# A change to a kernel

A Trainium2 kernel in raw Bass. Each change is traced through the code before it is run; then its result is given, and at the end why.

## The inputs

From the reference program:

~~~python
D_MODEL = 2048
BATCH = 1
SEQ = 256
DEPTH = 1
HEAD_DIM = 64
N_HEADS_SWA = 16
N_KV_SWA = 2
N_HEADS_FOX = 16
WINDOW = 128
BLOCK = 128
D_FF = 5632
CONV_WIDTH = 3
EPS = 1e-6
D_SWA = N_HEADS_SWA * HEAD_DIM
D_KV_SWA = N_KV_SWA * HEAD_DIM
D_FOX = N_HEADS_FOX * HEAD_DIM
D_MIX = D_SWA + D_FOX
D_IN = D_SWA + 2 * D_KV_SWA + 3 * D_FOX + N_HEADS_FOX
MIX_WIDTH = D_MODEL
HEAD_DIM_2 = 128
SB_HEADS = 8
SB_WIDTH = SB_HEADS * HEAD_DIM_2
SB_BLOCK = 128
GLA_HEADS = 4
GLA_HEAD_V = HEAD_DIM_2
GLA_HEAD_K = HEAD_DIM_2 // 2
GLA_WIDTH = GLA_HEADS * GLA_HEAD_V
GLA_KEY_WIDTH = GLA_HEADS * GLA_HEAD_K
GLA_GATE_RANK = 16
GLA_GATE_TAU = 16.0
GLA_CHUNK = 64
SGU_GROUPS = 4
SGU_WIDTH = MIX_WIDTH - SB_WIDTH - GLA_WIDTH
SGU_GROUP_DIM = SGU_WIDTH // SGU_GROUPS
SGU_CHUNK = 128
N_MIX_HEADS = MIX_WIDTH // HEAD_DIM_2
N_MEM = 256
XA_HEADS = 4
XA_HEAD_DIM = 128
XA_WIDTH = XA_HEADS * XA_HEAD_DIM
IN_WIDTH = sum(IN_SPLITS)
_drawn_inputs = setup_inputs
def setup_inputs(seed=0):
    out = dict(first_inputs(seed))
    for name, value in second_inputs(seed + 1).items():
        if name != "x":
            out[name + "_2"] = value
    return out
def setup_inputs(seed=0):
    import zlib
    import numpy as np
    out = dict(_drawn_inputs(seed))
    spreads = {}
    factors = {'conv_b': 3.208,
     'norm_mix_2': 5.144,
     'b_gla_gate_2': 7.893,
     'sgu_norm_2': 8.0,
     'b_sgu_2': 6.186,
     'out_norm_2': 8.0,
     'norm_xattn_2': 8.0,
     'norm_mem_2': 8.0,
     'final_norm_2': 2.76}
    for name, (base, spread) in spreads.items():
        noise = np.random.default_rng([zlib.crc32(name.encode()), seed]).standard_normal(out[name].shape)
        drawn = base * np.exp(spread * noise) if base else spread * noise
        out[name] = __import__('jax').numpy.asarray(drawn.astype(out[name].dtype))
    for name, factor in factors.items():
        out[name] = (out[name] * factor).astype(out[name].dtype)
    return out
~~~

## The kernel

This version passes the check below. Parts that the changes do not touch are left out, as marked.

~~~python
from contextlib import ExitStack
import concourse.bass as bass
from concourse import mybir
F32 = mybir.dt.float32
F32R = mybir.dt.float32r
BF16 = mybir.dt.bfloat16
I32 = mybir.dt.int32
ALU = mybir.AluOpType
ACT = mybir.ActivationFunctionType
AX = mybir.AxisListType.X
P = 128
S = 256
NB = S // P
D = 2048
# ... lines 15 to 17 left out
HD = 64
# ... lines 19 to 74 left out
def build(nc, A, out):
    with ExitStack() as ctx:
        def sem(name):
            return ctx.enter_context(nc.semaphore(name))
# ... lines 79 to 83 left out
        x_tok = keep("x_tok", [P, NB, D])
        raw = keep("raw", [P, SLOTS, PIECE + ROOM])
        w_hi = keep("w_hi", [P, SLOTS, PIECE + ROOM], F32R)
        w_lo = keep("w_lo", [P, SLOTS, PIECE + ROOM], F32R)
        ident = keep("ident", [P, P])
        tri = keep("tri", [P, P])
        ones = keep("ones", [P, P])
        gains = keep("gains", [P, GAIN_ROWS])
        (conv,) = region([("conv", [P, 4, 2 * FFT], F32)])
        (gate_up,) = region([("gate_up", [33, S], F32)])
        keep("conv_place", [P, 4, 2 * FFT])
        keep("fr_spacer", [P, 8])
        fr_raw = keep("fr_raw", [P, KC, 16])
        fr_both = keep("fr_both", [P, KC, 32], F32R)
        fr_hi, fr_lo = fr_both[:, :, 0:16], fr_both[:, :, 16:32]
        stat = keep("stat", [P, 4 * 64])
# ... lines 100 to 105 stand in the diff
        ffn_gain, y_tok = y_all[:, 0, :], (y_all[:, 3, :], y_all[:, 1, :])
        hold = ctx.enter_context(nc.sbuf_tensor("h_place", [P, 2 * KC * S], F32))
        (work, _, qaT, _, ka2, va, qbT, kbT, vb, eye2, eye_f, distm, foxm, probs, probsT, biased, sink, sink8,
         bf, fz, fm, fa, lf2, c8, cT2, gain_rows, conv_rows, junk, junk_d) = region([
             ("work", [P, NB, D], F32), ("sT_place", [P, D], F32), ("qaT", [P, 8, S], F32), ("ka_spacer", [P, S], F32),
             ("ka2", [P, 2, 2, S], F32), ("va", [P, NB, P], F32), ("qbT", [P, 8, S], F32), ("kbT", [P, 8, 2, S], F32),
             ("vb", [P, NB, 1024], F32), ("eye2", [P, NH], F32R), ("eye_f", [P, NH], F32), ("distm", [P, 384], F32), ("foxm", [P, 384], F32),
             ("probs", [P, 3, 384], F32), ("probsT", [P, 2, 384], F32), ("biased", [P, 2, 384], F32),
             ("sink", [P, NH], F32), ("sink8", [P, NH], F32), ("bf", [P, 16], F32), ("fz", [P, NB, 16], F32),
             ("fm", [P, NB, 16], F32), ("fa", [P, NB, 16], F32), ("lf2", [P, NB, P], F32), ("c8", [P, NB, 16], F32),
             ("cT2", [P, S], F32R), ("gain_rows", [GAIN_ROWS, P], F32), ("conv_rows", [2 * FFT, 4, P], F32),
             ("junk", [P, 2048], BF16), ("junk_d", [P, 2048], BF16)])
        k_dup = work[:, :, 0:256].rearrange("p b (v d n) -> p b v d n", v=2, d=2)
        _, sT_hi, sT_lo = region([("sT_after", [P, NB, D], F32), ("sT_hi", [P, 8, S], F32R), ("sT_lo", [P, 8, S], F32R)])
# ... lines 120 to 188 left out
        raw_loaded = [sem(f"raw_loaded{i}") for i in range(SLOTS)]
        hi_ready, lo_ready, mm_done = sem("hi_ready"), sem("lo_ready"), sem("mm_done")
        banks_free = sem("banks_free")
        x_loaded = [sem(f"x_loaded{i}") for i in range(4)]
        x_first = sem("x_first")
        f_loaded = [sem(f"f_loaded{i}") for i in range(4)]
        rows_loaded, consts_loaded = sem("rows_loaded"), sem("consts_loaded")
        conv_loaded, conv_T, conv_ready = sem("conv_loaded"), sem("conv_T"), sem("conv_ready")
        fr_loaded, fr_split_hi, fr_split_lo, fr_done = sem("fr_loaded"), sem("fr_split_hi"), sem("fr_split_lo"), sem("fr_done")
        ident_ready, pool_ready, dve_ready = sem("ident_ready"), sem("pool_ready"), sem("dve_ready")
        rows_T, tables_ready, first_row = sem("rows_T"), sem("tables_ready"), sem("first_row")
        k_T, lf_ready, lf_cleared = [sem(n) for n in ("k_T", "lf_ready", "lf_cleared")]
        squares, mean_ready, root_ready, rstd_ready, scaled = (
            sem("squares"), sem("mean_ready"), sem("root_ready"), sem("rstd_ready"), sem("scaled"))
        scaled_act = sem("scaled_act")
        tr_done, hiT_done, loT_done = sem("tr_done"), sem("hiT_done"), sem("loT_done")
        k_copied, k_cleared = sem("k_copied"), sem("k_cleared")
        f_z, f_abs, f_exp, f_ln, f_min, f_log, f_cum, f_c = [sem("f_" + n) for n in ("z", "abs", "exp", "ln", "min", "log", "cum", "c")]
        scores_done, biased_done, row_max, neg_max, exp_done, den_done, recip_done, probs_T, probsT_copied, pv_done, out_done = [
            sem(n) for n in ("scores_done", "biased_done", "row_max", "neg_max", "exp_done", "den_done", "recip_done",
                             "probs_T", "probsT_copied", "pv_done", "out_done")]
        gain_loaded, y_scaled, x_added = sem("gain_loaded"), sem("y_scaled"), sem("x_added")
        sq_first, mul_first, sums_ready = sem("sq_first"), sem("mul_first"), sem("sums_ready")
        up_scaled = sem("up_scaled")
        coef_ready, conv_tap2, conv_tap1, gelu_done, glu_done, g_hi_done, g_lo_done = [
            sem(n) for n in ("coef_ready", "conv_tap2", "conv_tap1", "gelu_done", "glu_done", "g_hi_done", "g_lo_done")]
        second_loaded, second_pool, second_dve = sem("second_loaded"), sem("second_pool"), sem("second_dve")
        r_one = sem("r_one")
        row_spread, row_ready = sem("row_spread"), sem("row_ready")
        swa_mean, swa_root, swa_rstd = sem("swa_mean"), sem("swa_root"), sem("swa_rstd")
        r_copied, gate_logits, ga_abs, ga_exp, ga_ln, ga_log, cum_done, b_ready = [
            sem(n) for n in ("r_copied", "gate_logits", "ga_abs", "ga_exp", "ga_ln", "ga_log", "cum_done", "b_ready")]
        cleared, rel_ready, decayed, qk_decayed, level_scores, level_added, gla_out, gla_copied = [
            sem(n) for n in ("cleared", "rel_ready", "decayed", "qk_decayed", "level_scores", "level_added", "gla_out", "gla_copied")]
        z_done, zs_done, zabs_done, zexp_done, zln_done, zmask_done, zmax_done, sp_done, spm_done, inc_done, t_done, a_done, so_done, so_copied = [
            sem(n) for n in ("z_done", "zs_done", "zabs_done", "zexp_done", "zln_done", "zmask_done", "zmax_done", "sp_done",
                             "spm_done", "inc_done", "t_done", "a_done", "so_done", "so_copied")]
        sgu_sq, sgu_mean, sgu_root, sgu_rstd, sgu_vn, sguT_done, sguT_ready, sgu_mixed, sgu_done = [
            sem(n) for n in ("sgu_sq", "sgu_mean", "sgu_root", "sgu_rstd", "sgu_vn", "sguT_done", "sguT_ready", "sgu_mixed", "sgu_done")]
        mem_loaded, hsq_done, hsum_done, hmean, hroot, hrstd, hscaled, hgated = [
            sem(n) for n in ("mem_loaded", "hsq_done", "hsum_done", "hmean", "hroot", "hrstd", "hscaled", "hgated")]
        xs_done, xmax_done, xneg_done, xexp_done, xrecip_done, xnorm_done, xpT_done, xpT_copied, xo_done, xo_hi, xo_lo = [
# ... lines 231 to 236 stand in the diff
            return stat[:, 4 * k:4 * k + n]
        def half_stat(half):
            return stat[:, 4:8].rearrange("p (b k) -> p b k", k=2)[:, :, half]
        def out_t(c):
            return (sT_hi[:, c, :], sT_lo[:, c, :]) if c < 8 else (hT_hi[:, c, :], hT_lo[:, c, :])
        def head_factor(b, c):
            return stat[:, 4 + 2 * b + c // 2:5 + 2 * b + c // 2]
        def wide(t, s, kcs, w, at=0):
            return t[:, s, at:at + kcs * w].rearrange("p (k n) -> p k n", k=kcs)
        def broadcast(ap, shape):
            return ap.unsqueeze(2).broadcast_to(shape)
        def x_bank(c, name="gla_qk"):
            pair = 2 - 2 * (GROUP[name][0] % 2)
            return bank[(4, 5, 6, 7, pair, pair + 1, 4, 5)[c // 2]][:, c % 2 * S:(c % 2 + 1) * S]
        def f_bank(c):
# ... lines 252 to 262 left out
        def _(sp):
            def load(src, row, kcs, col, w, u, i=None, step=0):
# ... lines 265 to 267 left out
                rows = src[row:row + kcs * P]
                cols = rows[:, col:col + w] if i is None or isinstance(col, int) else rows[:, bass.ds(col, w)]
# ... lines 270 to 277 left out
            def x_columns(lo, hi, done):
                sp.dma_start(x_tok[:, :, lo:hi], xr[:, :, lo:hi]).then_inc(done, 16)
# ... lines 280 to 300 left out
            for j in range(4):
                u = FIRST_PIECE[GROUP["kv_a"][0]] + j
                s = u % SLOTS
                rows = w_in[4 * j * P:4 * (j + 1) * P]
                sp.wait_ge(lo_ready, u - SLOTS + 1)
                dst = wide(raw, s, 4, KVF)
                sp.dma_start(dst[:, :, 0:256], rows[:, KA:KA + 256].rearrange("(k p) n -> p k n", p=P)).then_inc(raw_loaded[s], 16)
                sp.dma_start(dst[:, :, 256:KVF], rows[:, FB:FB + 16].rearrange("(k p) n -> p k n", p=P)).then_inc(f_loaded[j], 16)
# ... lines 309 to 353 left out
        def _(pool):
            pool.memset(ident[:, :], 0.0).then_inc(ident_ready, 1)
            pool.wait_ge(ident_ready, 1)
            pool.affine_select(out=ident[:, :], in_=ident[:, :], compare_op=ALU.not_equal, fill=1.0, base=0,
# ... lines 358 to 386 left out
            for c in range(2):
                for b in range(NB):
                    part = work[:, b, c * W:(c + 1) * W]
# ... lines 390 to 421 left out
        def _(act):
# ... lines 423 to 454 left out
            def phase(n):
                at = GAIN_AT[PHASES[n]]
                for c in range(KC):
                    if c % 2 == 0:
                        act.wait_ge(tr_done, (KC * n + c) // 2 + 1)
# ... lines 460 to 479 left out
            def first_chunks(q):
                at = GAIN_AT["pre_mix"]
                for c in range(4 * q, 4 * q + 4):
                    if c % 2 == 0:
                        act.wait_ge(tr_done, c // 2 + 1)
                    ins = act.activation(hT_hi[:, c, :], x_bank(c, "q_a"), ACT.Copy, scale=gains[:, at + c:at + c + 1])
                    if c % 2:
                        ins.then_inc(hiT_done, 1)
            def first_square(b, c):
# ... lines 489 to 492 left out
                square(x_tok[:, b, c * D // 2:(c + 1) * D // 2], part_sq[:, b, c:c + 1], squares, junk[:, 0:D // 2])
# ... lines 494 to 534 left out
            def out_squares(heads, b, col):
                act.wait_ge(out_done, heads.stop)
                square(work[:, b, HD * heads.start:HD * heads.stop], col, squares, junk[:, 0:HD * len(heads)])
# ... lines 538 to 580 left out
            def out_phase(chunks):
                at = GAIN_AT["grp"]
                for c in chunks:
                    if c % 2 == 0:
                        act.wait_ge(tr_done, (KC + c) // 2 + 1)
# ... lines 586 to 610 left out
            scale_part(work, work, 2, head_factor)
# ... lines 612 to 620 left out
            def x_squares(k, n):
                for b in range(NB):
                    for c in range(2):
                        act.wait_ge(x_added, n + 2 * b + c)
                        square(x_tok[:, b, c * D // 2:(c + 1) * D // 2], part_sq[:, b, c:c + 1], squares,
                               (junk if k == 3 else junk2)[:, 0:D // 2])
            act.wait_ge(squares, 12)
            for e, g in enumerate(GROUP["w_out_b"] + GROUP["w_out"]):
                group(g, take=lambda g=g, e=e: squares_out(g, 0, junk, e))
                act.wait_ge(banks_free, evacuated(g))
            root(3, 2, mean_ready, root_ready)
            def f_chunks(chunks):
                at = GAIN_AT["pre_ffn"]
                for c in chunks:
                    if c % 2 == 0:
                        act.wait_ge(tr_done, (2 * KC + c) // 2 + 1)
                    ins = act.activation(hT_hi[:, c, :], f_bank(c), ACT.Copy, scale=gains[:, at + c:at + c + 1])
                    if c % 2:
                        ins.then_inc(hiT_done, 1)
            def f_squares(c):
                for b in range(NB):
# ... lines 642 to 655 stand in the diff
                act.wait_ge(coef_ready, i + 1)
                act.wait_ge(up_scaled, 4 * i + 2 * e + 2)
                for ft in range(4):
                    ins = act.activation(cv[:, ft, :], bank[2 * (g % 2) + ft // 2][:, ft % 2 * S:(ft % 2 + 1) * S], ACT.Identity,
                                         bias=coef[:, e, 3, ft:ft + 1], scale=coef[:, e, 2, ft:ft + 1])
                ins.then_inc(conv_tap2, 1)
            def glu_hi(i):
                act.wait_ge(glu_done, i + 1)
                act.activation(g_hi[:, bass.ds(i * 4, 4), :], cv_val[:, :, :], ACT.Copy).then_inc(g_hi_done, 1)
            def up(i, last=None):
                group(GROUP["w_up"][0], i, 16, side=f_side if last is None else lambda j: glu_hi(last) if j == 2 else None)
                taps(0, i)
                def gelu(j):
                    if j == 1:
# ... lines 670 to 683 left out
                          take=lambda g=g, e=e, i=i: squares_out(g, i, junk2, 4 + e))
                    act.wait_ge(banks_free, evacuated(g) + i * 4)
            root(5, 4, mean_ready, root_ready)
            def x_chunks(chunks):
                at = GAIN_AT["norm_mix_2"]
                for c in chunks:
                    if c % 2 == 0:
                        act.wait_ge(tr_done, (3 * KC + c) // 2 + 1)
                    ins = act.activation(hT_hi[:, c, :], x_bank(c), ACT.Copy, scale=gains[:, at + c:at + c + 1])
                    if c % 2:
                        ins.then_inc(hiT_done, 1)
            def x_squares_of(c):
                for b in range(NB):
# ... lines 697 to 712 stand in the diff
            group(g)
            copy_out(gvv[:, 0, :], g, scale=st(5)[:, 0:1])
            def gate_logs():
                act.wait_ge(gate_logits, 1)
                act.activation(la[:, :, :].rearrange("p a b -> p (a b)"), bank[5][:, :], ACT.Abs).then_inc(ga_abs, 1)
                act.wait_ge(ga_abs, 1)
                act.activation(la[:, :, :], la[:, :, :], ACT.Exp, scale=-1.0).then_inc(ga_exp, 1)
                act.wait_ge(ga_exp, 1)
                act.activation(la[:, :, :], la[:, :, :], ACT.Ln, bias=1.0).then_inc(ga_ln, 1)
            def decay_sums():
                act.wait_ge(cum_done, 1)
                act.activation(bT[:, :, :].rearrange("p a b -> p (a b)"), bank[6][:, :], ACT.Copy, scale=1.0 / GATE_TAU).then_inc(b_ready, 1)
            def level(n):
# ... lines 726 to 806 left out
            def x_chunks(e):
                at = GAIN_AT["norm_xattn_2"]
                for c in range(4 * e, 4 * e + 4):
                    if c % 2 == 0:
                        act.wait_ge(tr_done, (6 * KC + c) // 2 + 1)
                    ins = act.activation(xT_hi[:, c, :], bank[4 + c // 2 % 4][:, c % 2 * S:(c % 2 + 1) * S], ACT.Copy,
                                         scale=gains[:, at + c:at + c + 1])
                    if c % 2:
                        ins.then_inc(hiT_done, 1)
            for e in range(4):
                g = GROUP["w_out2"][e]
                def x_columns(g=g, e=e):
                    for b in range(NB):
                        act.wait_ge(banks_free, evacuated(g) - 1 + b)
                        act.activation(junk2[:, b * W:(b + 1) * W], x_tok[:, b, e * W:(e + 1) * W], ACT.Square,
                                       accum_out=part_sq[:, b, e:e + 1]).then_inc(sq_first, 1)
                group(g, side=lambda j, e=e: x_chunks(e - 1) if e and j == 4 else None, take=x_columns)
                act.wait_ge(sq_first, 8 + 2 * (e + 1))
            def x_side(j):
                if j == 1:
                    x_chunks(3)
# ... lines 828 to 859 left out
            def last_square(e, b):
                act.wait_ge(banks_free, evacuated(GROUP["xo"][e]) - 1 + b)
                act.activation(junk2[:, b * W:(b + 1) * W], x_tok[:, b, e * W:(e + 1) * W], ACT.Square,
                               accum_out=part_sq[:, b, e:e + 1]).then_inc(sq_first, 1)
            def last_rows(b):
                act.wait_ge(rstd_ready, 9 + b)
                act.wait_ge(x_gained, 6)
                act.activation(mem_tok[:, b, 0:D // 2], x_tok[:, b, 0:D // 2], ACT.Copy, scale=st(16)[:, b:b + 1]).then_inc(out_act, 1)
# ... lines 868 to 881 left out
        def _(dve):
# ... lines 883 to 941 left out
            def first_chunks(q):
                at = GAIN_AT["pre_mix"]
                for c in range(4 * q, 4 * q + 4):
                    if c % 2 == 0:
                        dve.wait_ge(hiT_done, c // 2 + 1)
                    dve.scalar_tensor_tensor(out=hT_lo[:, c, :], in0=x_bank(c, "q_a"), scalar=gains[:, at + c:at + c + 1],
                                             in1=hT_hi[:, c, :].bitcast(F32), op0=ALU.mult, op1=ALU.subtract).then_inc(loT_done, 1)
            def rows_out(dst, g, b):
                dve.tensor_tensor(dst, out_of(g, b).rearrange("p (a n) -> p a n", n=S),
                                  x_row[:, :].unsqueeze(1).broadcast_to([P, 2, S]), ALU.mult).then_inc(banks_free, 1)
# ... lines 952 to 1007 left out
            def normalise(i):
                dve.wait_ge(pv_done, i + 1)
                dve.wait_ge(recip_done, i + 1)
                dve.tensor_tensor(work[:, :, i * HD:(i + 1) * HD], bank[7][:, 0:P].rearrange("p (b n) -> p b n", b=NB),
# ... lines 1012 to 1030 left out
            def first_rows(j):
                if j == 1:
                    dve.wait_ge(row_spread, 1)
                    dve.tensor_copy(x_row[:, :], bank[7][:, 0:S]).then_inc(row_ready, 1)
# ... lines 1035 to 1046 left out
            def second_queries(j):
                if j == 1:
# ... lines 1049 to 1052 left out
                    for half in range(2):
                        rows = slice(half * HD, (half + 1) * HD)
                        dve.tensor_copy(ka2[rows, :, half, :], bank[5][rows, :].rearrange("p (v n) -> p v n", v=2)).then_inc(k_copied, 1)
# ... lines 1056 to 1076 left out
            def k_halves(g, pair):
                dve.wait_ge(k_cleared, 2)
                for b in range(NB):
                    for half in range(2):
                        rows = slice(half * HD, (half + 1) * HD)
                        ins = dve.tensor_tensor(kbT[rows, pair + 2 * b:pair + 2 * b + 2, half, :],
                                                out_of(g, b)[rows, :].rearrange("p (a n) -> p a n", n=S),
                                                x_row[rows, :].unsqueeze(1).broadcast_to([HD, 2, S]), ALU.mult)
# ... lines 1085 to 1133 left out
            for b in range(NB):
                dve.tensor_scalar(work[:, b, 2 * W:3 * W], work[:, b, 2 * W:3 * W], head_factor(b, 2), None, ALU.mult).then_inc(scaled, 1)
# ... lines 1136 to 1146 left out
            for e, g in enumerate(GROUP["w_out_b"] + GROUP["w_out"]):
                group(g, take=lambda g=g, e=e: gained_out([work[:, b, :] for b in range(NB)], mix_gain, g, 0, e, e))
            def residual(n, k, src, m, done):
# ... lines 1150 to 1152 left out
                for b in range(NB):
                    for c in range(2):
                        cols = slice(c * D // 2, (c + 1) * D // 2)
                        dve.scalar_tensor_tensor(out=x_tok[:, b, cols], in0=src[:, b, cols], scalar=st(k)[:, b:b + 1],
                                                 in1=x_tok[:, b, cols], op0=ALU.mult, op1=ALU.add).then_inc(x_added, 1)
                dve.wait_ge(squares, done)
                total_squares(k + 1, 2)
            dve.wait_ge(banks_free, evacuated(GROUP["w_out"][-1]))
            total_squares(2)
            rstd(3, 2, 0, D)
            def onto_x_rows(c, blocks):
                cols = slice(c * D // 2, (c + 1) * D // 2)
                for b in blocks:
                    dve.scalar_tensor_tensor(out=x_tok[:, b, cols], in0=work[:, b, cols], scalar=st(2)[:, b:b + 1],
                                             in1=x_tok[:, b, cols], op0=ALU.mult, op1=ALU.add).then_inc(x_added, 1)
            def f_chunks(chunks):
                at = GAIN_AT["pre_ffn"]
                for c in chunks:
                    if c % 2 == 0:
                        dve.wait_ge(hiT_done, (2 * KC + c) // 2 + 1)
# ... lines 1173 to 1197 stand in the diff
                for b in range(NB):
                    o = bank[2 * (g % 2) + b][:, :].rearrange("p (a n) -> p a n", n=S)
                    dve.tensor_tensor(o, o, x_row[:, :].unsqueeze(1).broadcast_to([P, 2, S]), ALU.mult).then_inc(up_scaled, 1)
                dve.wait_ge(conv_tap2, 2 * i + e + 1)
                for tap in (1, 0):
                    back = 2 - tap
                    for ft in range(4):
                        ps = bank[2 * (g % 2) + ft // 2][:, ft % 2 * S:(ft % 2 + 1) * S]
                        ins = dve.scalar_tensor_tensor(out=cv[:, ft, back:S], in0=ps[:, 0:S - back], scalar=coef[:, e, tap, ft:ft + 1],
                                                       in1=cv[:, ft, back:S], op0=ALU.mult, op1=ALU.add)
                        if tap == 0 and ft % 2:
                            ins.then_inc(banks_free, 1)
                    if tap:
# ... lines 1211 to 1247 left out
            for i in range(2):
                for e in range(2):
                    g = GROUP["w_down"][e]
                    group(g, i, 48, side=last_glu if i + e == 0 else None,
                          take=lambda g=g, e=e, i=i: gained_out(y_tok, ffn_gain, g, i, 4 + e, e),
                          ahead=PLAN[g][1] - 1 if i + e == 2 else None, behind=1 if i + e == 0 else 0)
            dve.wait_ge(banks_free, evacuated(GROUP["w_down"][3]))
            total_squares(4)
            rstd(5, 4, 0, D)
            def onto_rows(c, blocks):
                cols = slice(c * D // 2, (c + 1) * D // 2)
                for b in blocks:
                    dve.scalar_tensor_tensor(out=x_tok[:, b, cols], in0=y_tok[b][:, cols], scalar=st(4)[:, b:b + 1],
                                             in1=x_tok[:, b, cols], op0=ALU.mult, op1=ALU.add).then_inc(x_added, 1)
            def x_chunks(chunks):
                at = GAIN_AT["norm_mix_2"]
                for c in chunks:
                    if c % 2 == 0:
                        dve.wait_ge(hiT_done, (3 * KC + c) // 2 + 1)
# ... lines 1267 to 1295 stand in the diff
                dve.wait_ge(second_dve, 1)
                dve.tensor_copy(lev[:, :], xor_s[:, :]).then_inc(second_dve, 1)
                dve.tensor_scalar(prod[:, 0:P], tri[:, :], -1024.0, 1024.0, ALU.mult, ALU.add).then_inc(second_dve, 1)
                dve.wait_ge(second_dve, 3)
                dve.tensor_tensor(lev[:, :], lev[:, :], prod[:, 0:P], ALU.add).then_inc(second_dve, 1)
                dve.wait_ge(second_dve, 4)
                for n in range(1, 8):
                    dve.tensor_scalar(levels[:, n - 1, :], lev[:, :], float(P >> n), None, ALU.is_ge).then_inc(second_dve, 1)
                dve.wait_ge(second_dve, 11)
                for n in range(1, 8):
                    dve.scalar_tensor_tensor(out=levels[:, n - 1, :], in0=lev[:, :], scalar=float(2 * (P >> n)), in1=levels[:, n - 1, :],
                                             op0=ALU.is_lt, op1=ALU.mult).then_inc(second_dve, 1)
                dve.tensor_scalar(levels[:, 7, :], lev[:, :], 1.0, None, ALU.is_lt).then_inc(second_dve, 1)
# ... lines 1309 to 1312 left out
            dve.scalar_tensor_tensor(out=gqk[:, 0, :, :], in0=out_of(g, 0).rearrange("p (a n) -> p a n", n=S), scalar=HD ** -0.5,
                                     in1=x_row[:, :].unsqueeze(1).broadcast_to([P, 2, S]), op0=ALU.mult, op1=ALU.mult
# ... lines 1315 to 1319 left out
            dve.tensor_tensor(rT[0:32, :], bank[4][0:32, 0:S], x_row[0:32, :], ALU.mult).then_inc(r_copied, 1)
# ... lines 1321 to 1495 left out
            def onto_x(g, i, step, col):
                for b in range(NB):
                    dst = x_tok[:, b, bass.ds(col, W)] if i is not None else x_tok[:, b, col:col + W]
                    dve.tensor_tensor(dst, out_of(g, b), dst, ALU.add).then_inc(banks_free, 1)
            def x_chunks(e):
                at = GAIN_AT["norm_xattn_2"]
                for c in range(4 * e, 4 * e + 4):
                    if c % 2 == 0:
                        dve.wait_ge(hiT_done, (6 * KC + c) // 2 + 1)
                    dve.scalar_tensor_tensor(out=xT_lo[:, c, :], in0=bank[4 + c // 2 % 4][:, c % 2 * S:(c % 2 + 1) * S],
                                             scalar=gains[:, at + c:at + c + 1], in1=xT_hi[:, c, :].bitcast(F32),
                                             op0=ALU.mult, op1=ALU.subtract).then_inc(loT_done, 1)
            for e in range(4):
                g = GROUP["w_out2"][e]
                group(g, side=lambda j, e=e: x_chunks(e - 1) if e and j == 4 else None,
                      take=lambda g=g, e=e: onto_x(g, None, 0, e * W))
            def x_side(j):
                if j == 1:
                    x_chunks(3)
# ... lines 1515 to 1554 left out
            for e in range(3):
# ... lines 1556 to 1564 left out
                for b in range(NB):
                    dve.wait_ge(sq_first, 16 + 2 * e + b + 1)
                    dve.tensor_tensor(x_tok[:, b, e * W:(e + 1) * W], x_tok[:, b, e * W:(e + 1) * W], out_gain[:, e * W:(e + 1) * W],
                                      ALU.mult).then_inc(x_gained, 1)
            def last_sum(b):
                g = GROUP["xo"][3]
                dst = x_tok[:, b, 3 * W:D]
# ... lines 1572 to 1582 left out
            def last_rows(b):
                dve.wait_ge(x_gained, 6)
                dve.tensor_scalar(mem_tok[:, b, 2 * W:3 * W], x_tok[:, b, 2 * W:3 * W], st(16)[:, b:b + 1], None, ALU.mult)
                dve.scalar_tensor_tensor(out=mem_tok[:, b, 3 * W:D], in0=x_tok[:, b, 3 * W:D], scalar=st(16)[:, b:b + 1],
# ... lines 1587 to 1596 left out
        def _(pe):
            def three(o, l_hi, l_lo, r_hi, r_lo, start, stop):
                pe.matmul(o, l_hi, r_hi, start=start, stop=False, skip_group_check=True)
                pe.matmul(o, l_hi, r_lo, start=False, stop=False, skip_group_check=True)
                return pe.matmul(o, l_lo, r_hi, start=False, stop=stop, skip_group_check=True)
# ... lines 1602 to 1631 left out
            def phase(n, src, done, done_act=None):
                g = READER[n]
                for q in range(KC // 2):
# ... lines 1635 to 1642 left out
                    for c in (2 * q, 2 * q + 1):
                        for b in range(NB):
                            ins = pe.transpose(bank[pair_bank(n, q)][:, c % 2 * S + b * P:c % 2 * S + (b + 1) * P],
                                               src[:, b, c * P:(c + 1) * P], ident[:, :])
                    ins.then_inc(tr_done, 1)
            def stay_warm(o, n):
                for _ in range(n):
                    pe.matmul(bank[o][:, 0:S], idle[:, 0:P], idle[:, :], start=True, stop=True)
            pe.wait_ge(dve_ready, 1)
            stay_warm(7, 12)
            pe.wait_ge(ident_ready, 2)
            pe.wait_ge(first_row, 16)
            pe.transpose(bank[6][:, 0:KC], gain_rows[0:KC, :], ident[0:KC, 0:KC]).then_inc(rows_T, 1)
            pe.wait_ge(tables_ready, 1)
            stay_warm(7, 10)
            def first_chunks(q):
                pe.wait_ge(x_loaded[q] if q else x_first, 16)
                for c in range(4 * q, 4 * q + 4):
                    if c == 2:
                        stay_warm(7, 4)
# ... lines 1663 to 1665 left out
                    for b in range(NB):
                        ins = pe.transpose(x_bank(c, "q_a")[:, b * P:(b + 1) * P], x_tok[:, b, c * P:(c + 1) * P], ident[:, :])
                    if c % 2:
                        ins.then_inc(tr_done, 1)
# ... lines 1670 to 1683 left out
            def spread_factors(k):
                for b in range(NB):
                    ins = pe.matmul(bank[7][:, b * P:(b + 1) * P], st(k)[:, b:b + 1].broadcast_to([P, P]), ident[:, :],
                                    start=True, stop=True)
                ins.then_inc(row_spread, 1)
            def key_rows():
                pe.wait_ge(banks_free, evacuated(1))
                for v in range(2):
                    for b in range(NB):
                        ins = pe.transpose(bank[5][:, v * S + b * P:v * S + (b + 1) * P],
                                           k_dup[:, b, v, :, :].rearrange("p d n -> p (d n)"), ident[:, :])
                ins.then_inc(k_T, 1)
            def table_rows():
# ... lines 1697 to 1699 left out
                for c in range(4):
                    pe.transpose(bank[4][:, c * 2 * FFT:(c + 1) * 2 * FFT], conv_rows[:, c, :], ident[0:2 * FFT, 0:2 * FFT])
                pe.transpose(bank[4][:, 4 * 2 * FFT:4 * 2 * FFT + GAIN_ROWS], gain_rows[:, :], ident[0:GAIN_ROWS, 0:GAIN_ROWS]
# ... lines 1703 to 1737 left out
            def turn(i):
# ... lines 1739 to 1744 left out
                for c in range(3):
                    ins = pe.transpose(bank[6][:, c * P:(c + 1) * P], probs[:, s, c * P:(c + 1) * P], ident[:, :])
# ... lines 1747 to 1786 left out
            stay_warm(7, 6)
# ... lines 1788 to 1790 left out
            def out_phase(quads):
                for q in quads:
# ... lines 1793 to 1800 left out
                    for c in (2 * q, 2 * q + 1):
                        for b in range(NB):
                            ins = pe.transpose(bank[pair_bank(1, q)][:, c % 2 * S + b * P:c % 2 * S + (b + 1) * P],
                                               work[:, b, c * P:(c + 1) * P], ident[:, :])
                    ins.then_inc(tr_done, 1)
# ... lines 1806 to 1835 left out
            out_piece(GROUP["w_out_a"][1], 3, 0)
            for g in GROUP["w_out_b"]:
                for j in range(4):
                    out_piece(g, j, 8)
            for g in GROUP["w_out"]:
                pe.wait_ge(banks_free, evacuated(g - 2))
                for j in range(8):
                    out_piece(g, j, 0)
            def f_chunks(chunks):
                for c in chunks:
                    for b in range(NB):
                        ins = pe.transpose(f_bank(c)[:, b * P:(b + 1) * P], x_tok[:, b, c * P:(c + 1) * P], ident[:, :])
                    if c % 2:
# ... lines 1849 to 1874 stand in the diff
                for e in range(2):
                    group(GROUP["w_up"][e], "T", i, 16)
            for i in range(2):
                for e in range(2):
                    group(GROUP["w_down"][e], "tok", i, 48, kcs=DOWN, a_hi=g_hi, a_lo=g_lo, chunks=True)
            def x_chunks(chunks):
                for c in chunks:
                    for b in range(NB):
                        ins = pe.transpose(x_bank(c)[:, b * P:(b + 1) * P], x_tok[:, b, c * P:(c + 1) * P], ident[:, :])
                    if c % 2:
# ... lines 1885 to 1905 stand in the diff
                pe.matmul(bank[4][0:32, 0:S], fr_both[:, k, :], hT_hi[:, k, :], start=k == 0, stop=False)
                ins = pe.matmul(bank[4][0:32, 0:S], fr_both[:, k, :], hT_lo[:, k, :], start=False, stop=k == KC - 1)
            ins.then_inc(fr_done, 1)
            def gate_mm(j):
                if j == 3:
                    pe.wait_ge(r_copied, 1)
                    pe.wait_ge(second_loaded, 80)
                    for b in range(NB):
                        ins = pe.matmul(bank[5][:, b * S:(b + 1) * S], rT[:, b * P:(b + 1) * P], gate_up[:, :], start=True, stop=True)
                    ins.then_inc(gate_logits, 1)
            group(GROUP["gla_v"][0], "tok", side=gate_mm)
            def gate_sums():
                pe.wait_ge(ga_log, 1)
# ... lines 1919 to 1959 left out
            def stick(i):
# ... lines 1961 to 1968 left out
                if 2 <= i < SB_HEADS + 2:
# ... lines 1970 to 1974 left out
                    pe.matmul(bank[5 + r][:, 0:384], tri_neg[:, :], z_p[:, r, :], start=True, stop=False, skip_group_check=True)
                    pe.matmul(bank[5 + r][:, P:256], ones_neg[:, :], z_p[:, r, 256:384], start=False, stop=True,
                              skip_group_check=True).then_inc(inc_done, 1)
# ... lines 1978 to 1991 left out
            def tail(j, n):
                if n == 0 and j == 0:
                    pe.wait_ge(t_done, SB_HEADS)
                    for k in range(SGU_GROUPS):
                        ins = pe.transpose(bank[6][:, k * P:(k + 1) * P], w_sgu[:, k, :], ident[:, :])
# ... lines 1997 to 2012 left out
            def x_chunks(e):
                pe.wait_ge(banks_free, evacuated(GROUP["w_out2"][e]))
                if e >= 2:
                    pe.wait_ge(loT_done, 6 * KC + 4 * (e - 1))
                for c in range(4 * e, 4 * e + 4):
                    for b in range(NB):
                        ins = pe.transpose(bank[4 + c // 2 % 4][:, c % 2 * S + b * P:c % 2 * S + (b + 1) * P],
                                           x_tok[:, b, c * P:(c + 1) * P], ident[:, :])
                    if c % 2:
                        ins.then_inc(tr_done, 1)
            for e in range(4):
                group(GROUP["w_out2"][e], "tok", first=5 if e == 0 else None,
                      side=lambda j, e=e: x_chunks(e - 1) if e and j == 4 else None)
            def x_side(j):
                if j == 1:
                    x_chunks(3)
# ... lines 2029 to 2033 left out
            stay_warm(free, 6)
# ... lines 2035 to 2040 left out
            stay_warm(free, 4)
            def x_turn(h):
                pe.wait_ge(xnorm_done, h + 1)
                for k in range(2):
                    for b in range(NB):
                        ins = pe.transpose(bank[4 + h][:, k * S + b * P:k * S + (b + 1) * P], x_p[:, h, b * S + k * P:b * S + (k + 1) * P], ident[:, :])
# ... lines 2047 to 2105 left out
~~~

## The check

Each version is built for the chip and then run in the instruction-level simulator with its race detector on. The run must end, and the outputs must be finite and agree with the reference within bounds. A version can fail by a data race, a semaphore race, a deadlock, NaN or inf, wrong values, a read of memory that it has not written, or a refusal by the build. The simulator fills memory that was never written with NaN and refuses most reads of bytes that still belong to an earlier tile.

## Change 1, to the kernel above

~~~diff
--- before.py
+++ after.py
@@ -100,6 +100,7 @@
         idle = ones[:, :].bitcast(BF16)
         part_sq = keep("part_sq", [P, NB, 8])
         x_row = keep("x_row", [P, S])
+        diag = x_row[:, :].rearrange("p (b n) -> p b n", b=NB)
         keep("spacer", [P, 16])
         hT_hi, hT_lo = region([("hT_hi", [P, KC, S], F32R), ("hT_lo", [P, KC, S], F32R)])
         (y_all,) = region([("y_all", [P, 4, D], F32)])
@@ -231,6 +232,7 @@
             sem(n) for n in ("xs_done", "xmax_done", "xneg_done", "xexp_done", "xrecip_done", "xnorm_done", "xpT_done",
                              "xpT_copied", "xo_done", "xo_hi", "xo_lo")]
         x_factors = sem("x_factors")
+        diag_ready = sem("diag_ready")
         stored, x_gained, first_block = sem("stored"), sem("x_gained"), sem("first_block")
         out_act, out_dve = sem("out_act"), sem("out_dve")
         def st(k, n=2):
@@ -642,14 +644,14 @@
                     act.wait_ge(x_added, 1 + 2 * c + b)
                     square(x_tok[:, b, c * D // 2:(c + 1) * D // 2], part_sq[:, b, c:c + 1], squares, junk[:, 0:D // 2])
             def f_side(j):
-                if j in (0, 1):
-                    f_chunks(range(8 + 4 * j, 12 + 4 * j))
-                if j == 2:
+                if j in (0, 1, 2):
+                    f_chunks(range(4 + 4 * j, 8 + 4 * j))
+                if j == 3:
+                    f_squares(0)
                     f_squares(1)
-                if j == 3:
+                if j == 4:
                     root(4, 3, mean_ready, root_ready)
-            f_chunks(range(8))
-            f_squares(0)
+            f_chunks(range(4))
             def taps(e, i):
                 g = GROUP["w_up"][e]
                 cv = (cv_gate, cv_val)[e]
@@ -697,16 +699,16 @@
                     act.wait_ge(x_added, 5 + 2 * c + b)
                     square(x_tok[:, b, c * D // 2:(c + 1) * D // 2], part_sq[:, b, c:c + 1], squares, junk2[:, 0:D // 2])
             def x_side(j):
-                if j in (0, 1):
-                    x_chunks(range(8 + 4 * j, 12 + 4 * j))
-                if j == 2:
+                if j in (0, 1, 2):
+                    x_chunks(range(4 + 4 * j, 8 + 4 * j))
+                if j == 3:
+                    x_squares_of(0)
                     x_squares_of(1)
-                if j == 3:
+                if j == 4:
                     root(6, 5, mean_ready, root_ready)
                     act.wait_ge(fr_loaded, 16)
                     act.activation(fr_hi[:, :, :], fr_raw[:, :, :], ACT.Copy).then_inc(fr_split_hi, 1)
-            x_chunks(range(8))
-            x_squares_of(0)
+            x_chunks(range(4))
             group(GROUP["gla_qk"][0], side=x_side)
             g = GROUP["gla_v"][0]
             act.wait_ge(rstd_ready, 6)
@@ -1173,25 +1175,28 @@
                     dve.scalar_tensor_tensor(out=hT_lo[:, c, :], in0=f_bank(c), scalar=gains[:, at + c:at + c + 1],
                                              in1=hT_hi[:, c, :].bitcast(F32), op0=ALU.mult, op1=ALU.subtract).then_inc(loT_done, 1)
             def f_side(j):
-                if j in (0, 1):
-                    f_chunks(range(8 + 4 * j, 12 + 4 * j))
-                if j == 2:
+                if j in (0, 1, 2):
+                    f_chunks(range(4 + 4 * j, 8 + 4 * j))
+                if j == 3:
                     dve.wait_ge(squares, 16)
                     total_squares(3, 2)
                     dve.tensor_scalar(st(3), st(3), 1.0 / D, EPS, ALU.mult, ALU.add).then_inc(mean_ready, 1)
-                if j == 3:
+                if j == 4:
                     dve.wait_ge(root_ready, 4)
                     dve.reciprocal(st(3), st(3)).then_inc(rstd_ready, 1)
-                if j == 5:
+                if j == 6:
                     dve.wait_ge(row_spread, 2)
                     dve.tensor_copy(x_row[:, :], bank[7][:, 0:S]).then_inc(row_ready, 1)
                     dve.wait_ge(row_ready, 2)
-            onto_x_rows(0, (0, 1))
+            def diagonal(k):
+                for b in range(NB):
+                    dve.tensor_scalar(diag[:, b, :], ident[:, :], st(k)[:, b:b + 1], None, ALU.mult).then_inc(diag_ready, 1)
+            diagonal(2)
+            onto_x_rows(0, (0,))
             f_chunks(range(2))
-            onto_x_rows(1, (0,))
+            onto_x_rows(0, (1,))
             f_chunks(range(2, 4))
-            onto_x_rows(1, (1,))
-            f_chunks(range(4, 8))
+            onto_x_rows(1, (0, 1))
             def taps(e, i):
                 g = GROUP["w_up"][e]
                 cv = (cv_gate, cv_val)[e]
@@ -1267,29 +1272,28 @@
                     dve.scalar_tensor_tensor(out=hT_lo[:, c, :], in0=x_bank(c), scalar=gains[:, at + c:at + c + 1],
                                              in1=hT_hi[:, c, :].bitcast(F32), op0=ALU.mult, op1=ALU.subtract).then_inc(loT_done, 1)
             def x_side(j):
-                if j in (0, 1):
-                    x_chunks(range(8 + 4 * j, 12 + 4 * j))
-                if j == 2:
+                if j in (0, 1, 2):
+                    x_chunks(range(4 + 4 * j, 8 + 4 * j))
+                if j == 3:
                     dve.wait_ge(squares, 20)
                     total_squares(5, 2)
                     dve.tensor_scalar(st(5), st(5), 1.0 / D, EPS, ALU.mult, ALU.add).then_inc(mean_ready, 1)
-                if j == 3:
+                if j == 4:
                     dve.wait_ge(root_ready, 6)
                     dve.reciprocal(st(5), st(5)).then_inc(rstd_ready, 1)
                     dve.wait_ge(fr_split_hi, 1)
                     dve.tensor_tensor(fr_lo[:, :, :], fr_raw[:, :, :], fr_hi[:, :, :].bitcast(F32), ALU.subtract).then_inc(fr_split_lo, 1)
-                if j == 5:
+                if j == 6:
                     dve.wait_ge(row_spread, 3)
                     dve.tensor_copy(x_row[:, :], bank[7][:, 0:S]).then_inc(row_ready, 1)
-                if j == 6:
                     level_masks()
-            onto_rows(0, (0, 1))
+            diagonal(4)
+            onto_rows(0, (0,))
             x_chunks(range(2))
-            onto_rows(1, (0,))
+            onto_rows(0, (1,))
             x_chunks(range(2, 4))
-            onto_rows(1, (1,))
+            onto_rows(1, (0, 1))
             split(FIRST_PIECE[GROUP["gla_qk"][0]] + SLOTS - 2)
-            x_chunks(range(4, 8))
             def level_masks():
                 dve.wait_ge(second_pool, 9)
                 dve.tensor_tensor(xor_s[:, :], xor_s[:, :], xor_t[:, :], ALU.bitwise_xor).then_inc(second_dve, 1)
@@ -1849,26 +1853,37 @@
                         ins.then_inc(tr_done, 1)
             def f_side(j):
                 if j == 0:
+                    pe.wait_ge(x_added, 2)
+                    f_chunks(range(4, 8))
+                if j == 1:
                     pe.wait_ge(x_added, 4)
                     pe.wait_ge(banks_free, evacuated(GROUP["w_out"][-1]))
                     f_chunks(range(8, 12))
-                if j == 1:
+                if j == 2:
                     pe.wait_ge(loT_done, 2 * KC + 4)
                     f_chunks(range(12, 16))
                 if j == 3:
                     pe.wait_ge(loT_done, 3 * KC)
                     nudge()
-                if j == 5:
+                if j == 6:
                     pe.wait_ge(rstd_ready, 4)
                     pe.wait_ge(loT_done, 2 * KC + 8)
                     spread_factors(3)
-                if j == 6:
                     nudge()
-            stay_warm(7, 16)
-            for n in (1, 2):
-                stay_warm(7, 8)
-                pe.wait_ge(x_added, n)
-            f_chunks(range(8))
+            def turned_sums(banks, rows, n):
+                for c in range(4):
+                    for b in range(NB):
+                        pe.matmul(banks(c)[:, b * P:(b + 1) * P], x_tok[:, b, c * P:(c + 1) * P], ident[:, :],
+                                  start=c % 2 == 0 and b == 0, stop=False, skip_group_check=True)
+                stay_warm(7, 12)
+                pe.wait_ge(diag_ready, n)
+                for c in range(4):
+                    for b in range(NB):
+                        ins = pe.matmul(banks(c)[:, b * P:(b + 1) * P], rows[b][:, c * P:(c + 1) * P], diag[:, b, :],
+                                        start=False, stop=True, skip_group_check=True)
+                    if c % 2:
+                        ins.then_inc(tr_done, 1)
+            turned_sums(f_bank, [work[:, b, :] for b in range(NB)], 2)
             group(GROUP["w_up"][0], "T", 0, 16, first=2, ahead=2, side=f_side)
             group(GROUP["w_up"][1], "T", 0, 16)
             with pe.Fori(1, 11) as i:
@@ -1885,21 +1900,20 @@
                         ins.then_inc(tr_done, 1)
             def x_side(j):
                 if j == 0:
+                    pe.wait_ge(x_added, 6)
+                    x_chunks(range(4, 8))
+                if j == 1:
                     pe.wait_ge(x_added, 8)
                     pe.wait_ge(banks_free, evacuated(GROUP["w_down"][3]))
                     x_chunks(range(8, 12))
-                if j == 1:
+                if j == 2:
                     pe.wait_ge(loT_done, 3 * KC + 4)
                     x_chunks(range(12, 16))
-                if j == 5:
+                if j == 6:
                     pe.wait_ge(rstd_ready, 6)
                     pe.wait_ge(loT_done, 3 * KC + 8)
                     spread_factors(5)
-            stay_warm(7, 16)
-            for n in (5, 6):
-                stay_warm(7, 8)
-                pe.wait_ge(x_added, n)
-            x_chunks(range(8))
+            turned_sums(x_bank, y_tok, 4)
             group(GROUP["gla_qk"][0], "T", first=3, ahead=2, side=x_side)
             pe.wait_ge(fr_split_lo, 1)
             for k in range(KC):
~~~

### Trace

1. Diff in order, what each hunk touches.
 - `diag` becomes a second name for the bytes of `x_row`, viewed [P, 2, 128] fp32.
 - New semaphore `diag_ready`.
 - ScalarE `f_side` and `x_side`: chunk copies move to j = 0, 1, 2, both squares to j = 3, the root to j = 4. Only chunks 0..3 are taken before the group.
 - VectorE `f_side` and `x_side`: same shift, with the row copy at j = 6. `diagonal(k)` is added. The residual add order becomes (0, block 0), chunks 0..1, (0, block 1), chunks 2..3, (1, both blocks).
 - TensorE: the transposes of chunks 0..7 after `x_added` are replaced by `turned_sums`, which makes matmuls of `x_tok` by `ident`, then of `work` or `y_tok` by `diag`. Chunks 4..7 move to j = 0 and the later sides shift.

2. Arithmetic of `turned_sums`. A matmul gives lhsT.T @ rhs. With lhsT = `x_tok[:, b, c*P:(c+1)*P]` and rhs = `ident`, the result is x transposed, [feature, token]. With lhsT = `rows[b][:, c*P:(c+1)*P]` and rhs = `diag[:, b, :]`, each token's column is scaled by its `st(k)[:, b]`. The sum is (x + factor * row) transposed, the same value as the transpose of the residual. Operands are fp32 in SBUF and the output is fp32 in PSUM, which is legal.

3. Accumulation bits. `start=c % 2 == 0 and b == 0` clears the bank at c = 0, b = 0. `x_bank(0)` is bank 4 columns 0:256 and `x_bank(1)` is bank 4 columns 256:512; c = 2, 3 take bank 5. After the clear, (c0, b1), (c1, b0) and (c1, b1) find clear bits and overwrite disjoint columns. The second pass finds set bits and adds. The Trainium skill's PSUM page gives exactly this rule. `stay_warm(7, 12)` goes to bank 7 and does not clear 4 or 5. The body of `f_bank` is left out, so its numbers are not checked; two chunks per bank is what the `c % 2` handling suggests.

4. `diag` bytes. Writer: `dve.tensor_scalar(diag[:, b, :], ident[:, :], st(k)[:, b:b + 1], None, ALU.mult).then_inc(diag_ready, 1)`, two increments per call, so values 2 and 4. Waits are `diag_ready` at 2, then 4. Each value can be met only by the intended increments, since VectorE is the sole incrementer. The next writer of `x_row` in the first case is the j = 6 copy behind `row_spread`. The spread sits on TensorE after the diagonal matmuls, and they complete in program order. This closes.

5. Counts on `x_added`. VectorE adds: (c0, b0) = 1, (c0, b1) = 2, (c1, b0) = 3, (c1, b1) = 4. ScalarE waits `1 + 2 * c + b`, giving 1, 2, 3, 4. TensorE waits 2 before chunks 4..7 (columns 512:1024) and 4 before chunks 8..11. The second site reads 6 and 8 after four more. All agree.

6. Possible cycle. TensorE waits `diag_ready` 2, which VectorE produces with no wait on the new TensorE work. Then `tr_done` rises, ScalarE copies, VectorE subtracts chunks 0..1, adds block 1, and j = 0 on TensorE passes. No cycle shows in the printed lines; the bodies of `group` are left out.

7. Reads of `x_tok` by the first pass. Before the change TensorE passed `pe.wait_ge(x_added, n)` before reading. Now the first loop reads the old `x_tok[:, 0, 0:512]` and `x_tok[:, 1, 0:512]` and must finish before VectorE overwrites them in place. What holds VectorE back?
 The VectorE lines are `diagonal(2)`, then `onto_x_rows(0, (0,))`, which writes `out=x_tok[:, b, cols]` for b = 0, columns 0:1024. Only after that comes `f_chunks(range(2))`, whose `dve.wait_ge(hiT_done, ...)` follows ScalarE's `tr_done` wait.

8. Block 1 first. `onto_x_rows(0, (1,))` stands after `f_chunks(range(2))`. That needs `hiT_done`, hence `tr_done`, which is incremented at c = 1 of the second pass. Matmuls complete in program order, so all eight first-pass reads are over. Block 1 is ordered, and so is the later `onto_x_rows(1, (0, 1))`.

9. Block 0. Candidate edges from TensorE to VectorE after the first pass begins: the first-pass matmuls carry no `then_inc`; `stay_warm` carries none; the first increment is `ins.then_inc(tr_done, 1)` after the `diag_ready` wait. VectorE, before the block 0 add, waits on `banks_free` for the last w_out group, then on what `total_squares(2)` and `rstd(3, 2, 0, D)` ask. The bodies of those are left out, but their printed partner is ScalarE's `root(3, 2, mean_ready, root_ready)`. That descends from the w_out matmuls, which come before the first pass on TensorE, not after it. No semaphore value can testify that the first-pass reads of `x_tok[:, 0, 0:512]` are done.
 So the read of c = 0..3, b = 0 by TensorE and the write by VectorE are unordered: a write after read. In time the matmuls probably run first, while the norm chain takes longer, but nothing enforces it. The values may therefore come out right while the detector still objects.

10. The second site has the same shape: `diagonal(4)`, `onto_rows(0, (0,))`, then `x_chunks(range(2))`. TensorE reads `x_tok[:, 0, 0:512]` in `turned_sums(x_bank, y_tok, 4)` with no increment until the second pass. It is exposed in the same way.

11. Remaining places. Reads of `work` and `y_tok` by the second pass come after `diag_ready`, which follows VectorE's `banks_free` wait for their evacuation. Their values are the scaled rows that the old residual used. The first-pass reads of earlier `x_tok` content follow loads or adds that fed the norms before it. `level_masks` now runs directly after the row copy; its own waits on `second_pool` and `second_dve` remain.

12. Weighing. Arithmetic, bits, counts and the diagonal hold. The fault met first is the block 0 residual add, which overwrites `x_tok[:, 0, 0:1024]` with nothing to order it after the unsignalled `x_tok` matmuls. It is unordered on every schedule, so the race detector should report it at the first site, before any value is compared. The forecast is a data race.

Verdict before the run: it fails with a data race (chance of passing: 7 in 100).

### Result

The version failed with a data race.

~~~text
RaceCondition: Single-core race (core 0)
WRITE(x_tok) without proper synchronization with prior op READ(x_tok) which is PE instruction #2227, but this WRITE is only synchronized with PE instructions through #2226.
Prior Instruction I-8325 :  PE Matmult out=[dt.float32@upper_set:[[2048, 128], [1, 128]]] in=[dt.float32@ident_set:[[128, 128], [1, 128]], dt.float32@x_tok_set:[[4096, 128], [1, 128]]] start_tensor_calc=True stop_tensor_calc=False tile_size=(128, 128) tile_position=(0, 0) 
Current Instruction I-4363 : DVE TensorScalarPtr out=[dt.float32@x_tok_set:[[4096, 128], [1, 1024]]] in=[dt.float32@work_set:[[4096, 128], [1, 1024]], dt.float32@stat_set+8:[[256, 128], [1, 1]], dt.float32@x_tok_set:[[4096, 128], [1, 1024]]] op0=AluOpType.mult reverse0=False op1=AluOpType.add reverse1=False apply_transpose=False is_tensor_scalar_addr=False is_scalar_tensor_tensor=True is_tensor_tensor_scan=False negate_second_output=False  update:S[x_added]++1
~~~

## Trying a fix

Steps 9 and 10 found it. READ #2227 is the first-pass matmul with `ident`, `start_tensor_calc=True`; WRITE I-4363 is VectorE's 1024-column `onto_x_rows(0, (0,))`, covered only through PE #2226. A repair must signal the first pass's end to VectorE, also before `onto_rows(0, (0,))`.

~~~diff
--- before.py
+++ after.py
@@ -234,4 +234,5 @@
         x_factors = sem("x_factors")
         diag_ready = sem("diag_ready")
+        x_turned = sem("x_turned")
         stored, x_gained, first_block = sem("stored"), sem("x_gained"), sem("first_block")
         out_act, out_dve = sem("out_act"), sem("out_dve")
@@ -1193,4 +1194,5 @@
                     dve.tensor_scalar(diag[:, b, :], ident[:, :], st(k)[:, b:b + 1], None, ALU.mult).then_inc(diag_ready, 1)
             diagonal(2)
+            dve.wait_ge(x_turned, 1)
             onto_x_rows(0, (0,))
             f_chunks(range(2))
@@ -1289,4 +1291,5 @@
                     level_masks()
             diagonal(4)
+            dve.wait_ge(x_turned, 2)
             onto_rows(0, (0,))
             x_chunks(range(2))
@@ -1874,6 +1877,7 @@
                 for c in range(4):
                     for b in range(NB):
-                        pe.matmul(banks(c)[:, b * P:(b + 1) * P], x_tok[:, b, c * P:(c + 1) * P], ident[:, :],
-                                  start=c % 2 == 0 and b == 0, stop=False, skip_group_check=True)
+                        ins = pe.matmul(banks(c)[:, b * P:(b + 1) * P], x_tok[:, b, c * P:(c + 1) * P], ident[:, :],
+                                        start=c % 2 == 0 and b == 0, stop=False, skip_group_check=True)
+                ins.then_inc(x_turned, 1)
                 stay_warm(7, 12)
                 pe.wait_ge(diag_ready, n)
~~~

The eighth first-pass matmul completes last and raises `x_turned`, so both block 0 adds follow every read. The second increment follows the first wait through `x_added`. No cycle appears: the first pass needs neither `diag_ready` nor the add, and `diagonal` stands before the wait. One more semaphore should fit. The main risk is a fault in the shifted sides or at the second site that the first stop hid, since `group` is left out. Chance of passing: 85 in 100.

The patched version passed the check.

The pass confirms the forecast in the simulator; the patched version was not run on a chip. The patch cures the fault: each block 0 add now waits for its own first pass, while `diagonal` still runs ahead. It gives up only the freedom to add before those reads finish. The failing run stopped at the first site, so the wait at 2 was never tested alone.

## Why change 1 failed

The rule comes from the overview page of the Trainium skill: engines are independent, so a write over bytes that another engine reads needs a semaphore edge. The earlier kernel had one in `pe.wait_ge(x_added, n)`, which let TensorE read only after the add.

A chip could be harmed too: if the add ran first, the scaled row would be counted twice (not run).

The trace in hindsight. The forecast of a data race was right, and step 9 decided it. That step partly rested on the left-out bodies of `total_squares` and `rstd`; "through #2226" settles that doubt. Step 8 recounts correctly: eight reads, and block 1 is ordered through `tr_done` and `hiT_done`.

Step 10's second site is real by the code, but the failing run stopped earlier, so that pair was not reported. The patched version guards both sites.

Step 1 is inexact in two phrases. Not all "the later sides shift": TensorE's two `nudge()` calls in `f_side` stay at j = 3 and j = 6. Of the transposes of chunks 0..7, `turned_sums` replaces only those of chunks 0..3; chunks 4..7 are still transposed, at j = 0. The `f_bank` doubt of step 3 and the `group` doubt of step 6 are settled by the patched version's pass, in the simulator.

To carry over. When a change makes one engine read a buffer's old contents before another engine updates it in place, look for an increment on the last such read, or on a later instruction that completes after it, and for a wait before the first overwrite that depends on it, directly or through another engine. An increment that comes only later in the reader's stream protects only the writes placed after such a wait.
